# A change to a kernel

A Trainium2 kernel in Tile for eight cores. Each change is traced through the code before it is run; then its result is given, and at the end why.

## The inputs

From the reference program:

~~~python
D_MODEL = 1024
BATCH = 1
SEQ = 256
DEPTH = 2
GRID_W = 64
NA_HEADS = 8
NA_HEAD_DIM = 64
NA_WIDTH = NA_HEADS * NA_HEAD_DIM
NA_KH_MAX = 8
NA_KW = 16
FN_GROUPS = 8
FN_GROUP_DIM = 64
FN_WIDTH = FN_GROUPS * FN_GROUP_DIM
LRU_BLOCKS = 8
LRU_BLOCK_DIM = 64
LRU_WIDTH = LRU_BLOCKS * LRU_BLOCK_DIM
LRU_C = 8.0
CONV_W = 4
CONV_PAD_LEFT = 2
N_BRANCH = 3
BRANCH_WIDTH = 512
SPLITS = [NA_WIDTH, 2 * NA_WIDTH, 3 * NA_WIDTH, 3 * NA_WIDTH + FN_WIDTH,
          3 * NA_WIDTH + FN_WIDTH + LRU_WIDTH, 3 * NA_WIDTH + FN_WIDTH + 2 * LRU_WIDTH]
IN_COLS = 3 * NA_WIDTH + FN_WIDTH + 2 * LRU_WIDTH + N_BRANCH * D_MODEL
D_FF = 3 * D_MODEL
N_EXPERTS = 8
TOP_K = 2
D_FF_EXPERT = D_FF // TOP_K
N_DENSE = (DEPTH + 1) // 2
N_MOE = DEPTH // 2
RMS_EPS = 1e-6
kernel_name = 'hybrid_na_fnet_rglru_moe_encoder'
_drawn_inputs = setup_float32
def setup_float32(seed: int = 0) -> dict:
    key = jax.random.key(0)
    ks = jax.random.split(key, 24)
    f32 = jnp.float32
    def nrm(kk, shape, scale):
        return jax.random.normal(kk, shape, f32) * scale
    a_c = jax.random.uniform(ks[11], (DEPTH, 2, LRU_WIDTH), f32, 0.9, 0.999)
    a_base = a_c ** (1.0 / LRU_C)
    lru_lambda = jnp.log(a_base) - jnp.log1p(-a_base)
    return {
        'x': nrm(ks[0], (BATCH, SEQ, D_MODEL), 1.0),
        'norm_mix_g': 1.0 + nrm(ks[1], (DEPTH, D_MODEL), 0.02),
        'w_in': nrm(ks[2], (DEPTH, D_MODEL, IN_COLS), D_MODEL ** -0.5),
        'b_in': nrm(ks[3], (DEPTH, IN_COLS), 0.02),
        'na_rpb': nrm(ks[4], (DEPTH, NA_HEADS, 2 * NA_KH_MAX - 1, 2 * NA_KW - 1), 0.02),
        'conv_w': nrm(ks[5], (DEPTH, CONV_W, LRU_WIDTH), CONV_W ** -0.5),
        'conv_b': nrm(ks[6], (DEPTH, LRU_WIDTH), 0.02),
        'lru_wa': nrm(ks[7], (DEPTH, 2, LRU_BLOCKS, LRU_BLOCK_DIM, LRU_BLOCK_DIM), LRU_BLOCK_DIM ** -0.5),
        'lru_ba': nrm(ks[8], (DEPTH, 2, LRU_WIDTH), 0.02),
        'lru_wx': nrm(ks[9], (DEPTH, 2, LRU_BLOCKS, LRU_BLOCK_DIM, LRU_BLOCK_DIM), LRU_BLOCK_DIM ** -0.5),
        'lru_bx': nrm(ks[10], (DEPTH, 2, LRU_WIDTH), 0.02),
        'lru_lambda': lru_lambda,
        'w_branch': nrm(ks[12], (DEPTH, N_BRANCH, BRANCH_WIDTH, D_MODEL), BRANCH_WIDTH ** -0.5),
        'w_out': nrm(ks[13], (DEPTH, D_MODEL, D_MODEL), D_MODEL ** -0.5),
        'norm_ffn_g': 1.0 + nrm(ks[14], (DEPTH, D_MODEL), 0.02),
        'ffn_w_gu': nrm(ks[15], (N_DENSE, D_MODEL, 2 * D_FF), D_MODEL ** -0.5),
        'ffn_w_down': nrm(ks[16], (N_DENSE, D_FF, D_MODEL), D_FF ** -0.5),
        'router_w': nrm(ks[17], (N_MOE, D_MODEL, N_EXPERTS), D_MODEL ** -0.5),
        'moe_w_gu': nrm(ks[18], (N_MOE, N_EXPERTS, D_MODEL, 2 * D_FF_EXPERT), D_MODEL ** -0.5),
        'moe_w_down': nrm(ks[19], (N_MOE, N_EXPERTS, D_FF_EXPERT, D_MODEL), D_FF_EXPERT ** -0.5),
        'final_g': 1.0 + nrm(ks[20], (D_MODEL,), 0.02),
    }
def setup_float32(seed=0):
    import zlib
    import numpy as np
    out = dict(_drawn_inputs(seed))
    spreads = {}
    factors = {'na_rpb': 14.599, 'lru_ba': 26.001, 'lru_bx': 7.631, 'final_g': 8.692}
    for name, (base, spread) in spreads.items():
        noise = np.random.default_rng([zlib.crc32(name.encode()), seed]).standard_normal(out[name].shape)
        drawn = base * np.exp(spread * noise) if base else spread * noise
        out[name] = __import__('jax').numpy.asarray(drawn.astype(out[name].dtype))
    for name, factor in factors.items():
        out[name] = (out[name] * factor).astype(out[name].dtype)
    return out
def setup_inputs():
    return {k: jnp.asarray(v).astype(jnp.bfloat16) for k, v in setup_float32(0).items()}
~~~

## The kernel

This version passes the check below. Parts that the changes do not touch are left out, as marked.

~~~python
import contextlib
import numpy as np
import concourse.bass as bass
from concourse import mybir
BF = mybir.dt.bfloat16
F16 = mybir.dt.float16
F32 = mybir.dt.float32
ALU = mybir.AluOpType
AF = mybir.ActivationFunctionType
RG = [list(range(8))]
ALL = ("core_a", "core_b", "hbm")
CAP = 96
def input_shard_spec():
    return {
        "na_rpb": (None, ALL, None, None),
        "conv_w": (None, None, ALL),
        "conv_b": (None, ALL),
        "lru_wa": (None, None, ALL, None, None),
        "lru_wx": (None, None, ALL, None, None),
        "lru_ba": (None, None, ALL),
        "lru_bx": (None, None, ALL),
        "lru_lambda": (None, None, ALL),
# ... lines 23 to 45 left out
def kernel(tc, ins, outs):
    nc = tc.nc
    out = outs[0]
    T = _tables()
    dr = {k: nc.inline_tensor(v, name="tbl_" + k) for k, v in T.items()}
    pid = nc.partition_id()
    with contextlib.ExitStack() as es:
# ... lines 53 to 55 left out
        pp = es.enter_context(tc.psum_pool(name="pp", bufs=7))
        pw = es.enter_context(tc.psum_pool(name="pw", bufs=1))
        def W(shape, dt, name, tag=None):
            return wp.tile(shape, dt, name=name, tag=tag or name)
        def S(shape, dt, name, bufs=1, tag=None):
            return ap.tile(shape, dt, name=name, tag=tag or name, bufs=bufs)
        def PS(shape=(128, 512), dt=F32):
            return pp.tile(list(shape), dt, name="bank", tag="bank")
        es.enter_context(tc.manual_schedule(engines={mybir.EngineType.PE, mybir.EngineType.Pool}))
        sy, sc, ve, po, pe = nc.sync, nc.scalar, nc.vector, nc.gpsimd, nc.tensor
        def after(dma, inst):
            tc.add_manual_dep(dma.ins, inst.ins.name,
                              mybir.DependencyInfo(mybir.DependencyClass.Sync, mybir.DependencyReason.DATA))
# ... lines 69 to 71 left out
        ident = W([128, 128], F16, "ident")
        def where(out_, in_, pattern, base, mult, op, fill=0.0):
            po.affine_select(out=out_, in_=in_, pattern=pattern, compare_op=op, fill=fill, base=base, channel_multiplier=mult)
        where(identb[:], one16[:], [[-1, 128]], 0, 1, ALU.is_equal)
        where(ident[:], one16[:], [[-1, 128]], 0, 1, ALU.is_equal)
        xt = S([128, 2, 1024], BF, "xt", tag="rcv")
        for h in range(2):
            sy.dma_start(out=xt[:, h], in_=ins["x"][0, h * 128:h * 128 + 128, :])
        gn = W([128, 2, 8], BF, "gn")
        sc.dma_start(out=gn[:], in_=ins["norm_mix_g"].rearrange("l (p s) -> p l s", s=8))
        wa = [W([128, 8, 7, 64], BF, f"wa{l}") for l in range(2)]
        wg = [W([128, 8, 3, 128], BF, f"wg{l}") for l in range(2)]
        wb, wo = {}, {}
        SEG = {"q": 0, "k": 1, "v": 2, "uf": 3, "ux": 4, "ug": 5}
        PLACE = [("ux", 0), ("q", 2), ("uf", 3), ("k", 4), ("ug", 5), ("v", 6)]
        win = [ins["w_in"][l].rearrange("(p s) c -> p s c", s=8) for l in range(2)]
        def load_wa(l, nm):
            pl = dict(PLACE)[nm]
            return sy.dma_start(out=wa[l][:, :, pl, :], in_=win[l][:, :, bass.ds(pid * 64 + SEG[nm] * 512, 64)])
        def load_wg(l, k):
            return sy.dma_start(out=wg[l][:, :, k, :], in_=win[l][:, :, bass.ds(pid * 128 + 3072 + k * 1024, 128)])
        def load_wb(l):
            wb[l] = W([128, 3, 4, 128], BF, f"wb{l}", tag="wb")
            return sy.dma_start(out=wb[l][:], in_=ins["w_branch"][l].rearrange("k (p s) c -> p k s c", s=4))
# ... lines 96 to 99 left out
        cb = W([128, 2], BF, "cb")
        lrp = W([128, 3, 2], BF, "lrp")
        def load_lrp(j, nm):
            po.dma_start(out=lrp[:, j, :], in_=ins[nm].rearrange("l a d -> (a d) l"))
        load_lrp(0, "lru_lambda")
        for h in range(2):
            po.dma_start(out=cw[h * 64:h * 64 + 64], in_=ins["conv_w"].rearrange("l t d -> d l t"))
        braw = W([128, 2, 2, 64], BF, "braw")
        for j, nm in enumerate(("lru_wa", "lru_wx")):
            po.dma_start(out=braw[:, j], in_=ins[nm].rearrange("l a o c d -> (a o c) l d"))
        for j, nm in ((1, "lru_ba"), (2, "lru_bx")):
            load_lrp(j, nm)
        brow = W([1, 2, 6, 64], BF, "brow")
        load_wa(0, "ux")
        sy.dma_start(out=brow[:, 0], in_=ins["b_in"][0:1, 0:3072].rearrange("o (g r) -> o g r", g=6)[:, :, bass.ds(pid * 64, 64)])
        for nm in ("q", "uf", "k"):
            load_wa(0, nm)
        for h in range(2):
# ... lines 118 to 121 left out
        def load_rb(l):
            return sy.dma_start(out=rb[:, l], in_=bass.AP(rpt, l * 465 + 4 * 31 - 48, [[1, 64], [31, 7], [1, 64]]))
# ... lines 124 to 126 left out
        sy.dma_start(out=dft[:], in_=dr["dft"][:, :])
# ... lines 128 to 133 left out
        for j, nm in enumerate(("norm_ffn_g", "norm_mix_g")):
# ... lines 135 to 156 left out
        fg = W([128, 128], BF, "fg")
# ... lines 158 to 178 left out
        late += [lambda: sy.dma_start(out=fg[:], in_=ins["final_g"][bass.ds(pid * 128, 128)].rearrange("(o c) -> o c", o=1).to_broadcast([128, 128]))]
        def release(n, inst):
            for _ in range(n):
                if late:
                    after(late.pop(0)(), inst)
        ones = W([128, 128], BF, "ones")
        ve.memset(ones[:], 1.0)
        ones32 = W([128, 128], F32, "ones32")
        ve.memset(ones32[:], 1.0)
        row1 = W([128, 256], F16, "row1")
        ve.memset(row1[:], 1.0)
        half = W([128, 2], F32, "half")
        ve.memset(half[:], -0.5)
        gnf = W([128, 8], F32, "gnf")
        ve.tensor_copy(gnf[:], gn[:, 0, :])
        uxp = S([128, 259], F16, "uxp")
        ve.memset(uxp[:], 0.0)
        uxb = W([128, 2, 259], F16, "uxb")
        ve.memset(uxb[:], 0.0)
        bd = W([128, 2, 2, 128], BF, "bd")
        ve.memset(bd[:], 0.0)
        def behind(second, first):
            tc.add_manual_dep(second.ins, first.ins.name,
                              mybir.DependencyInfo(mybir.DependencyClass.NoSync, mybir.DependencyReason.DATA))
        turn = [0]
        st = {}
        def entry(*dsts):
            turn[0] += 1
            cm = tc.collective(replica_groups=RG, shared_outs=list(dsts), sems=len(dsts), stream=("even", "odd")[turn[0] % 2])
            return cm, cm.__enter__()
        def bcast(*jobs, entered=None):
            cm, cc = entered or entry(*[j[0] for j in jobs])
            incs = []
            for i, (dst, src, pattern, sizes, form) in enumerate(jobs):
                incs.append(cc.remote_dma_broadcast_einops(dst, src, remote_sem=cc.sems[i], sizes=sizes, **{form: pattern}))
            for i, j in enumerate(jobs):
                cc.wait_inc(cc.sems[i], incs[i], acquire=[j[0]])
            cm.__exit__(None, None, None)
        def r_cols(ssum):
            ms = S([128, 2], F32, "ms")
            ims = ve.tensor_scalar(ms[:], ssum, 1.0 / 1024, 1e-6, ALU.mult, ALU.add)
            rc = S([128, 2], F32, "rc")
            po.tensor_tensor(rc[:], ms[:], half[:], ALU.pow)
            return ms, rc, ims
        def r_diag(ms, rc, want_rms):
            dr_ = S([128, 2, 128], F32, "dr")
            for h in range(2):
                st["dr"] = ve.tensor_scalar(dr_[:, h, :], ident[:], rc[:, h:h + 1], None, ALU.mult)
            if not want_rms:
                return dr_, None
            rm_ = S([128, 2], F32, "rmsc")
            ve.tensor_tensor(rm_[:], ms[:], rc[:], ALU.mult)
            dm = S([128, 2, 128], F16, "dm")
            for h in range(2):
                ve.tensor_scalar(dm[:, h, :], ident[:], rm_[:, h:h + 1], None, ALU.mult)
            return dr_, dm
        def r_spread(dr_):
            pr = PS()
            pe.matmul(pr[:, 0:256], ones32[:], dr_[:].rearrange("p a b -> p (a b)"), start=True, stop=True)
            r = S([128, 256], F32, "r")
            sc.activation(r[:], pr[:, 0:256], AF.Copy)
            return pr, r
        def residual(pds, hown, gcol, n, mm, meanwhile=None):
            hn = S([128, 256], F32, "hown", bufs=2)
            sso = S([128, 2], F32, "sso")
            xg = S([128, 2, 8, 128], F16, "xg", bufs=2)
            pss = PS()
            jobs = []
            sqs = []
            for t in range(2):
                mm(t)
                tok = slice(t * 128, t * 128 + 128)
                ve.scalar_tensor_tensor(hn[:, tok], pds[t][:, 0:128], 0.5, hown[:, tok], ALU.mult, ALU.add)
                x16 = S([128, 128], F16, f"x16{t}", bufs=2)
                ve.tensor_scalar(x16[:], hn[:, tok], gcol, None, ALU.mult)
                sq = S([128, 128], BF, f"sqo{t}")
                sc.activation(sq[:], hn[:, tok], AF.Square)
                sqs.append(sq)
                jobs.append((xg[:, t], x16[:], "R (d s) f -> S (R d) s f", {"s": 8}, "repeat"))
            fill(x16[:], 2, 128)
            for t in range(2):
                pe.matmul(pss[:, t:t + 1], sqs[t][:], ones[:, 0:1], start=True, stop=True)
            release(n, ve.tensor_copy(sso[:], pss[:, 0:2]))
            ssa = S([128, 8, 2], F32, "ssa")
            jobs.append((ssa[:], sso[:], "R p f -> S p R f", None, "repeat"))
            bcast(*jobs)
            if meanwhile is not None:
                meanwhile()
                fill(x16[:], 6, 128)
            else:
                fill(x16[:], 12, 128)
            ssum = S([128, 2], F32, "ssum")
            ve.tensor_reduce(ssum[:], ssa[:].rearrange("p r h -> p h r"), axis=mybir.AxisListType.X, op=ALU.add)
            return xg, ssum, hn
        scrap = pw.tile([128, 512], F32, name="scrap")
        def fill(src, n, w=256):
            for _ in range(n):
                pe.matmul(scrap[:, 0:w], ident[0:src.shape[0], :], src, start=True, stop=True)
        def mixer(l, xg, rcs, st, gcol, n0, n1, n2, n3, hook):
            w = wa[l]
            ms, rc, _ = rcs
            def half(ps, c0, t, stop=False):
                for s in range(8):
                    lh = w[:, s, c0:c0 + 2, :].rearrange("p a b -> p (a b)")
                    i_ = pe.matmul(ps[:, t * 128:t * 128 + 128], lh, xg[:, t, s, :], start=(t == 0 and s == 0), stop=(stop and t == 1 and s == 7))
                return i_
            def whole(ps, c0, stop=False):
                for s in range(8):
                    lh = w[:, s, c0:c0 + 2, :].rearrange("p a b -> p (a b)")
                    i_ = pe.matmul(ps[:, 0:256], lh, xg[:, :, s, :], start=(s == 0), stop=(stop and s == 7))
                return i_
            def close(ps, c0):
                lh = brep[:, l, c0:c0 + 2, :].rearrange("p a b -> p (a b)")
                for h in range(2):
                    pe.matmul(ps[:, h * 128:h * 128 + 128], lh, dm[:, h, :], start=False, stop=(h == 1))
            def value(h):
                for s in range(8):
                    pe.matmul(pv[:, h, 0:64], xg[:, h, s, :], w[:, s, 6, :], start=(s == 0), stop=(s == 7))
            p3 = PS()
            pc = PS()
            release(n0, whole(p3, 0, True) if l == 0 else half(p3, 0, 0))
            def conv(src, first):
                for t in range(4):
                    pe.matmul(pc[:, 0:256], dg[:, l, t, :], src[:, t:t + 256], start=(first and t == 0), stop=(not first and t == 3))
            if l == 0:
                drd, dm = rr0
                prep_cols(0)
                pr, r = r_spread(drd)
                hook(0)
                ve.tensor_tensor(uxp[0:64, 2:258], p3[0:64, 0:256], r[0:64], ALU.mult)
                ve.tensor_tensor(uxp[64:128, 256:0:-1], p3[64:128, 0:256], r[64:128], ALU.mult)
                p1 = PS()
                whole(p1, 2)
                close(p1, 2)
                conv(uxb[:, 0], True)
                p2 = PS()
                whole(p2, 4)
                close(p2, 4)
                hook(1)
                conv(uxp, False)
                pv = PS((128, 2, 256))
                value(0)
                value(1)
            else:
                p1 = PS()
                half(p1, 2, 0)
                pv = PS((128, 2, 256))
                value(0)
                half(p3, 0, 1, True)
                p3s = S([128, 256], F32, "p3s")
                sc.activation(p3s[:], p3[:, 0:256], AF.Copy)
                conv(uxb[:, 1], True)
                drd, dm = r_diag(ms, rc, True)
                pr, r = r_spread(drd)
                half(p1, 2, 1)
                close(p1, 2)
                p2 = PS()
                whole(p2, 4)
                close(p2, 4)
                ve.tensor_tensor(uxp[0:64, 2:258], p3s[0:64], pr[0:64, 0:256], ALU.mult)
                ve.tensor_tensor(uxp[64:128, 256:0:-1], p3s[64:128], pr[64:128, 0:256], ALU.mult)
                conv(uxp, False)
                value(1)
            vt = S([128, 2, 64], F16, "vt")
            for h in range(2):
                sc.activation(vt[:, h, :], pv[:, h, 0:64], AF.Copy, scale=rc[:, h:h + 1])
            qf = S([128, 256], F16, "qf")
            iqf = ve.tensor_tensor(qf[:], p1[:, 0:256], r[:], ALU.mult)
            if l == 0:
                behind(ve.tensor_copy(cbf[:], cb[:]), iqf)
            c = S([128, 256], F16, "c")
            ve.tensor_scalar(c[:], pc[:, 0:256], cbf[:, l:l + 1], None, ALU.add)
            kg = S([128, 256], F16, "kg")
            ve.tensor_tensor(kg[:], p2[:, 0:256], r[:], ALU.mult)
            prr = PS((128, 2, 256))
            for j in range(2):
                pe.matmul(prr[:, j, :], bd[:, j, l, :], c[:], start=True, stop=True)
            yAB = S([128, 4, 2, 256], F16, "yAB")
            yC = S([128, 4, 256], F16, "yC")
# ... lines 358 to 368 left out
            tg = S([128, 256], F32, "tg")
            sc.activation(tg[64:128], u2[64:128], AF.Tanh, scale=0.7978845608028654)
            pS = PS((128, 2, 256))
            for qt in range(2):
                pe.matmul(pS[:, qt, :], qf[0:64, qt * 128:qt * 128 + 128], kg[0:64, :], start=True, stop=True)
            sm = S([128, 2, 256], F32, "sm")
            mx = S([128, 2], F32, "mx")
            for qt in range(2):
                j = 2 - 2 * qt
                ve.tensor_tensor_reduce(sm[:, qt, :], pS[:, qt, :], bias8[:, l, j:j + 4, :].rearrange("p a b -> p (a b)"), 1.0, -3e38, ALU.add, ALU.max, mx[:, qt:qt + 1])
            nm = S([128, 2], F32, "nm")
            pr_ = S([128, 2, 256], F16, "pr_")
# ... lines 381 to 425 left out
            mul = S([128, 256], F32, "mul")
            imul = sc.activation(mul[:], om[:], AF.Sqrt, scale=0.25)
            iy = sc.activation(yab[:, 1, :], pB[0:64, 0:256], AF.Copy)
            behind(iy, imul)
            iy2 = sc.activation(yab[:, 0, :], py[0:64, 0:256], AF.Identity, bias=bv[:, l:l + 1])
            behind(iy2, iy)
            gl = S([128, 256], F32, "gl")
            behind(ve.scalar_tensor_tensor(gl[64:128], tg[64:128], 1.0, u, ALU.add, ALU.mult), ip)
            bt = S([128, 256], F32, "bt")
            ve.tensor_tensor(bt[:], mul[:], ic[:], ALU.mult)
# ... lines 436 to 450 left out
            for k in range(3):
                behind(sc.activation(gt[:, k, :], gs[:, k, :], AF.Tanh, scale=0.5, bias=bgh[:, l, k:k + 1]), iy2)
            fill(hs[:], 6)
            pk = [PS((128, 4, 128)) for t in range(2)]
            pk2 = PS((128, 4, 128))
            mall = S([128, 2, 8, 128], F16, "mall")
            m = S([128, 2, 3, 128], F16, "m")
            def branch(t, k):
                for s in range(4):
                    rhs = yC[:, s, t * 128:t * 128 + 128] if k == 2 else yAB[:, s, k, t * 128:t * 128 + 128]
                    dst = pk2[:, t, :] if k == 2 else pk[t][:, k, :]
                    pe.matmul(dst, wb[l][:, k, s, :], rhs, start=(s == 0), stop=(s == 3))
            for t in range(2):
                tok = slice(t * 128, t * 128 + 128)
                branch(t, 0)
                branch(t, 1)
                ve.scalar_tensor_tensor(m[:, t, 0:2], gt[:, 0:2, tok], 1.0, pk[t][:, 0:2, :], ALU.add, ALU.mult)
                im = ve.tensor_tensor(m[:, t, 0, :], m[:, t, 0, :], m[:, t, 1, :], ALU.add)
            jobs = []
            for t in range(2):
                tok = slice(t * 128, t * 128 + 128)
                branch(t, 2)
                behind(ve.scalar_tensor_tensor(m[:, t, 2], gt[:, 2, tok], 1.0, pk2[:, t, :], ALU.add, ALU.mult), im)
                im = ve.tensor_tensor(m[:, t, 0, :], m[:, t, 0, :], m[:, t, 2, :], ALU.add)
                jobs.append((mall[:, t], m[:, t, 0, :], "R (d s) f -> S (R d) s f", {"s": 8}, "repeat"))
            release(n2, im)
            bcast(*jobs)
            fill(m[:, 0, 0, :], 20, 128)
            pds = [PS() for t in range(2)]
            def mm(t):
                for s in range(8):
                    pe.matmul(pds[t][:, 0:128], wo[l][:, s, :], mall[:, t, s, :], start=(s == 0), stop=(s == 7))
            return residual(pds, st["hown"], gcol(), n3, mm)
        ssum = S([128, 2], F32, "ssum")
        sqj = S([128, 1024], BF, "sqj", tag="part")
        for h in range(2):
            isq = sc.activation(sqj[:], xt[:, h, :], AF.Square, accum_out=ssum[:, h:h + 1])
        rcs0 = r_cols(ssum[:])
        xg = S([128, 2, 8, 128], F16, "xg", bufs=2)
        def spin(n):
            for _ in range(n):
                pe.matmul(scrap[:, 0:128], ones[:], ones[:], start=True, stop=True)
        spin(24)
        SB = ((0, 1, 2), (3, 4, 5), (6, 7))
        pxs = [PS((128, 4, 2, 128), BF) for _ in SB]
        for h in range(2):
            for px, ss_ in zip(pxs, SB):
                for k, s in enumerate(ss_):
                    pe.transpose(px[:, k, h, :], xt[:, h, s:1024:8], identb[:])
        spin(12)
        for b, (px, ss_) in enumerate(zip(pxs, SB)):
            for k, s in enumerate(ss_):
                if b == 2:
                    behind(sc.activation(xg[:, :, s, :], px[:, k], AF.Copy, scale=gnf[:, s:s + 1]), isq)
                else:
                    ie = ve.tensor_scalar(xg[:, :, s, :], px[:, k], gnf[:, s:s + 1], None, ALU.mult)
                    if b:
                        behind(ie, rcs0[2])
        lf = W([128, 2], F32, "lf")
        neg = W([128, 2], F32, "neg")
        ab = W([128, 2], F32, "ab")
# ... lines 512 to 514 left out
        def softplus_head():
            ve.tensor_copy(lf[:], lrp[:, 0, :])
            ve.tensor_scalar(neg[:], lf[:], -1.0, None, ALU.mult)
            ve.tensor_tensor(ab[:], lf[:], neg[:], ALU.min)
            ve.tensor_scalar(sp4[:], neg[:], 0.0, 4.0, ALU.max, ALU.mult)
            ew = W([128, 2], F32, "ew")
            sc.activation(ew[:], ab[:], AF.Exp)
            den = W([128, 2], F32, "den")
            ve.tensor_scalar(den[:], ew[:], 2.0, None, ALU.add)
            return ew, den
        def softplus_tail(ew, den):
            ve.reciprocal(den[:], den[:])
            ve.tensor_tensor(sv[:], ew[:], den[:], ALU.mult)
            s2 = W([128, 2], F32, "s2")
            ve.tensor_tensor(s2[:], sv[:], sv[:], ALU.mult)
            poly = W([128, 2], F32, "poly")
            ve.tensor_scalar(poly[:], s2[:], 1.0 / 15, None, ALU.mult)
            for cc in (13, 11, 9, 7, 5, 3):
                ve.scalar_tensor_tensor(poly[:], poly[:], 1.0 / cc, s2[:], ALU.add, ALU.mult)
            ve.scalar_tensor_tensor(poly[:], poly[:], 1.0, sv[:], ALU.add, ALU.mult)
            ve.scalar_tensor_tensor(sp4[:], poly[:], 8.0, sp4[:], ALU.mult, ALU.add)
            ve.tensor_scalar(nsp4[:], sp4[:], -1.0, None, ALU.mult)
        softplus_tail(*softplus_head())
        rr0 = r_diag(rcs0[0], rcs0[1], True)
        cwf = W([128, 2, 4], F16, "cwf")
        po.tensor_copy(cwf[0:64], cw[0:64])
        po.tensor_copy(cwf[64:128], cw[64:128, :, ::-1])
        dg = W([128, 2, 4, 128], F16, "dg")
        def make_dg(l):
            return ve.tensor_tensor(dg[:, l], ident[:].rearrange("p (o c) -> p o c", o=1).to_broadcast([128, 4, 128]),
                                    cwf[:, l, :].rearrange("p (t o) -> p t o", o=1).to_broadcast([128, 4, 128]), ALU.mult)
        ve.tensor_copy(wa[0][:, :, 1, :], wa[0][:, :, 0, :])
        behind(make_dg(0), st["dr"])
        for a in range(2):
            po.tensor_copy(bd[a * 64:a * 64 + 64, :, :, a * 64:a * 64 + 64], braw[a * 64:a * 64 + 64])
        cbf = W([128, 2], F32, "cbf")
        lbh = W([128, 3, 2], F32, "lbh")
        po.tensor_scalar(lbh[:], lrp[:], 0.5, None, ALU.mult)
        bgh = W([128, 2, 3], F32, "bgh")
        brep = W([128, 2, 7, 64], BF, "brep")
        bias8 = W([128, 2, 6, 64], F32, "bias8")
        bv = W([64, 2], F32, "bv")
        def prep_cols(l):
            pbx = PS()
            for h in range(2):
                pe.matmul(pbx[h * 64:h * 64 + 64, 0:1], brow[0:1, l, SEG["ux"], :], ones[0:1, 0:1], start=True, stop=True)
            pe.matmul(pbx[0:64, 1:2], brow[0:1, l, SEG["v"], :], ones[0:1, 0:1], start=True, stop=True)
            bux = S([128, 1], F32, "bux")
            behind(ve.tensor_copy(bux[:], pbx[:, 0:1]), st["dr"])
            ve.tensor_copy(bv[:, l:l + 1], pbx[0:64, 1:2])
            for lo, hi, o in ((0, 64, 2), (64, 128, 1)):
                ve.tensor_scalar(uxb[lo:hi, l, o:o + 256], row1[lo:hi], bux[lo:hi], None, ALU.mult)
        def prep_bias(l):
            pb = PS()
            for nm, pl in PLACE + [("ux", 1)]:
                pe.matmul(pb[:, pl * 64:pl * 64 + 64], ones[0:1, :], brow[0:1, l, SEG[nm], :], start=True, stop=True)
            sc.activation(brep[:, l].rearrange("p a b -> p (a b)"), pb[:, 0:448], AF.Copy)
        def prep_rpb(l):
            prb = PS((128, 8, 64))
            for h in range(2):
                pe.matmul(prb[h * 64:h * 64 + 64, 0:6, :].rearrange("p a b -> p (a b)"), flip[:], rb[:, l, 1 - h:7 - h, :].rearrange("p a b -> p (a b)"), start=True, stop=True)
            ve.scalar_tensor_tensor(bias8[:, l], prb[:, 0:6, :], 8.0, msk[:].rearrange("p (o c) -> p o c", o=1).to_broadcast([128, 6, 64]), ALU.mult, ALU.add)
        gow = W([128, 2, 2], F32, "gow")
        def hook0(i):
            if i == 0:
                prep_bias(0)
                where(flip[:], one16[0:64, 0:64], [[1, 64]], -63, 1, ALU.is_equal)
                po.tensor_scalar(ii[:].rearrange("p a b -> p (a b)"), ident[:], 0.5, None, ALU.mult)
                po.memset(msk[:], 0.0)
                for h in range(2):
                    ph = slice(h * 64, h * 64 + 64)
                    where(msk[ph, 0:48], msk[ph, 0:48], [[1, 48]], 8, -1, ALU.is_ge, -1e30)
                    where(msk[ph, 16:64], msk[ph, 16:64], [[-1, 48]], -8, 1, ALU.is_gt, -1e30)
                po.tensor_scalar(ncds[:], cds[:], -1.0, None, ALU.mult)
            elif i == 1:
                prep_rpb(0)
            else:
                hown = S([128, 256], F32, "hown", bufs=2)
                px = PS((128, 4, 256), BF)
                for h in range(2):
                    pe.transpose(px[:, 0, h * 128:h * 128 + 128], xt[:, h, bass.ds(pid * 128, 128)], identb[:])
                behind(ve.tensor_copy(hown[:], px[:, 0, :]), st["yc"])
                po.tensor_copy(gow[:], gor[:])
                po.tensor_scalar(bgh[:], bgr[:], 0.5, None, ALU.mult)
                st["hown"] = hown
        xg, ssum, hown = mixer(0, xg, rcs0, st, lambda: gow[:, 0, 0:1], 2, 2, 1, 9, hook0)
        ms, rc, _ = r_cols(ssum[:])
        acts = []
        jobs = []
        for i in range(3):
            pgu = PS((128, 2, 256))
# ... lines 606 to 632 left out
        pds = [PS() for t in range(2)]
        for i in range(2):
            for t in range(2):
                for s in range(8):
                    pe.matmul(pds[t][:, 0:128], fdn[:, s, i, :], acts[i][:, s, t * 128:t * 128 + 128], start=(i == 0 and s == 0), stop=False)
        def mm(t):
            for s in range(8):
                pe.matmul(pds[t][:, 0:128], fdn[:, s, 2, :], acts[2][:, s, t * 128:t * 128 + 128], start=False, stop=(s == 7))
        def next_layer():
            prep_cols(1)
            prep_bias(1)
            prep_rpb(1)
            behind(make_dg(1), im)
            behind(ve.tensor_copy(wa[1][:, :, 1, :], wa[1][:, :, 0, :]), im)
        xg, ssum, hown = residual(pds, hown, gow[:, 1, 1:2], 14, mm, next_layer)
        st["hown"] = hown
        xg, ssum, hown = mixer(1, xg, r_cols(ssum[:]), st, lambda: gow[:, 0, 1:2], 0, 3, 2, 2, lambda i: None)
        ms, rc, ims = r_cols(ssum[:])
        pl = PS((128, 2, 256))
        for h in range(2):
            for s in range(8):
# ... lines 654 to 666 left out
        lo = S([128, 2, 8], F32, "lo")
# ... lines 668 to 686 left out
        def combine():
# ... lines 688 to 693 left out
            ve.tensor_tensor(d[:], d[:], mk[:], ALU.mult)
        def gather(c0):
            pg = S([128, 2, CAP], F16, "pg")
            for h in range(2):
# ... lines 698 to 712 left out
            return xsel
        def scatter_matrix(c0, tag="pct"):
            pcw = S([128, 2, CAP], F16, "pcw")
            ppc = PS((128, 1024), F16)
# ... lines 717 to 736 left out
        def expert_down(ae, pct, put):
            pys = [PS() for _ in range(4)]
            for e, span in [(0, range(6)), (1, range(6))] + [(e, (i,)) for i in range(6, 12) for e in range(2)]:
                for i in span:
                    for q in range(2):
                        o = e * 512 + q * 256
                        pe.matmul(pys[2 * e + q][0:CAP, 0:256], ae[:, i, :], mdn[i][:, o:o + 256], start=(i == 0), stop=(i == 11))
            for e in range(2):
                ye = S([128, 512], F16, "ye", bufs=2)
                sc.activation(ye[0:CAP, 0:256], pys[2 * e][0:CAP, 0:256], AF.Copy)
                ve.tensor_copy(ye[0:CAP, 256:512], pys[2 * e + 1][0:CAP, 0:256])
                for h in range(2):
                    pq = PS()
                    pe.matmul(pq[:], pct[0:CAP, h * 128:h * 128 + 128], ye[0:CAP, :], start=True, stop=True)
                    put(e, h, pq)
        xsel = gather(0)
        combine()
        h16 = S([128, 256], F16, "h16")
# ... lines 755 to 758 left out
        rcm = S([128, 8, 256], F16, "rcm", tag="rcv")
        def cols(t):
            return t[:].rearrange("p (a b) -> p a b", b=128)
        def put_copy(e, h, pq):
            if h:
                sc.activation(parts[:, 4 * e:4 * e + 4, h, :], cols(pq), AF.Copy)
            else:
                ve.tensor_copy(parts[:, 4 * e:4 * e + 4, h, :], cols(pq))
        pz = PS()
        ET = mybir.EngineType
        n_own = nc.values_load(cnt[0:1, 0:1], engines=[ET.PE, ET.Activation, ET.DVE, ET.Pool, ET.SP], min_val=0, max_val=256)
        def put_add(e, h, pq):
            ve.tensor_tensor(parts[:, 4 * e:4 * e + 4, h, :], cols(pq), parts[:, 4 * e:4 * e + 4, h, :], ALU.add)
# ... lines 772 to 778 left out
        with arm.Else():
            expert_down(ae, pct, put_copy)
        bcast((rcm[:], parts[:].rearrange("p s h d -> p s (h d)"), "R p S f -> S p R f", None, "rearrange"))
        for h in range(2):
            pe.matmul(pz[:, h * 128:h * 128 + 128], h16[:, h * 128:h * 128 + 128], ident[:], start=(h == 0), stop=False)
        for q in range(8):
            pe.matmul(pz[:, 0:256], ident[:], rcm[:, q, :], start=False, stop=(q == 7))
        zs = S([128, 2], F32, "zs")
        zz = S([128, 2, 128], F32, "zz")
        zf = S([128, 2, 128], F16, "zf")
        sc.activation(zz[:, 0, :], pz[:, 0:128], AF.Square, accum_out=zs[:, 0:1])
        for h in range(2):
            ve.tensor_tensor(zf[:, h, :], pz[:, h * 128:h * 128 + 128], fg[:], ALU.mult)
        sc.activation(zz[:, 1, :], pz[:, 128:256], AF.Square, accum_out=zs[:, 1:2])
        zall = S([128, 2, 8, 128], F16, "zall", tag="mall")
        zsa = S([128, 8, 2], F32, "zsa")
        ov = out[0].rearrange("(h p) f -> h p f", h=2)
# ... lines 796 to 812 left out
~~~

## The check

Each version is built for the chip and then run in the instruction-level simulator with its race detector on. The run must end, and the outputs must be finite and agree with the reference within bounds. A version can fail by a data race, a semaphore race, a deadlock, NaN or inf, wrong values, a read of memory that it has not written, or a refusal by the build. The simulator fills memory that was never written with NaN and refuses most reads of bytes that still belong to an earlier tile. Tile gives a tile its slot at its first write; tiles of one tag take their slots in the order in which the code first writes them, while other ready work may be reordered; a deadlock over slots is found when the kernel is built. The race detector takes semaphore waits and drains, with what follows from them, as order. Queue order serves between TensorE's matmuls and transposes, except in the row-tile case below; on another engine it does not order a compute instruction's write after an earlier compute instruction's read, whatever the distance. It also counts as data races, when nothing orders them, two engines on one PSUM bank and 32-partition quadrant, reads included; two matmuls from different row tiles of one tiling mode into one bank and quadrant; and two Pool instructions in which different Q7 cores both read or both write the same 16 partitions, the cores being counted from each operand's start partition. A wait on an engine's compute instruction covers its earlier compute instructions. Most reads of SBUF or PSUM bytes last written under another tensor's name are refused, padding included.

## Change 1, to the kernel above

~~~diff
--- before.py
+++ after.py
@@ -78,7 +78,7 @@
         for h in range(2):
             sy.dma_start(out=xt[:, h], in_=ins["x"][0, h * 128:h * 128 + 128, :])
         gn = W([128, 2, 8], BF, "gn")
-        sc.dma_start(out=gn[:], in_=ins["norm_mix_g"].rearrange("l (p s) -> p l s", s=8))
+        sy.dma_start(out=gn[:], in_=ins["norm_mix_g"].rearrange("l (p s) -> p l s", s=8))
         wa = [W([128, 8, 7, 64], BF, f"wa{l}") for l in range(2)]
         wg = [W([128, 8, 3, 128], BF, f"wg{l}") for l in range(2)]
         wb, wo = {}, {}
@@ -107,8 +107,6 @@
         braw = W([128, 2, 2, 64], BF, "braw")
         for j, nm in enumerate(("lru_wa", "lru_wx")):
             po.dma_start(out=braw[:, j], in_=ins[nm].rearrange("l a o c d -> (a o c) l d"))
-        for j, nm in ((1, "lru_ba"), (2, "lru_bx")):
-            load_lrp(j, nm)
         brow = W([1, 2, 6, 64], BF, "brow")
         load_wa(0, "ux")
         sy.dma_start(out=brow[:, 0], in_=ins["b_in"][0:1, 0:3072].rearrange("o (g r) -> o g r", g=6)[:, :, bass.ds(pid * 64, 64)])
@@ -185,16 +183,12 @@
         ve.memset(ones[:], 1.0)
         ones32 = W([128, 128], F32, "ones32")
         ve.memset(ones32[:], 1.0)
-        row1 = W([128, 256], F16, "row1")
-        ve.memset(row1[:], 1.0)
         half = W([128, 2], F32, "half")
         ve.memset(half[:], -0.5)
         gnf = W([128, 8], F32, "gnf")
         ve.tensor_copy(gnf[:], gn[:, 0, :])
         uxp = S([128, 259], F16, "uxp")
         ve.memset(uxp[:], 0.0)
-        uxb = W([128, 2, 259], F16, "uxb")
-        ve.memset(uxb[:], 0.0)
         bd = W([128, 2, 2, 128], BF, "bd")
         ve.memset(bd[:], 0.0)
         def behind(second, first):
@@ -214,9 +208,7 @@
             for i, j in enumerate(jobs):
                 cc.wait_inc(cc.sems[i], incs[i], acquire=[j[0]])
             cm.__exit__(None, None, None)
-        def r_cols(ssum):
-            ms = S([128, 2], F32, "ms")
-            ims = ve.tensor_scalar(ms[:], ssum, 1.0 / 1024, 1e-6, ALU.mult, ALU.add)
+        def r_pow(ms, ims):
             rc = S([128, 2], F32, "rc")
             po.tensor_tensor(rc[:], ms[:], half[:], ALU.pow)
             return ms, rc, ims
@@ -258,7 +250,7 @@
             fill(x16[:], 2, 128)
             for t in range(2):
                 pe.matmul(pss[:, t:t + 1], sqs[t][:], ones[:, 0:1], start=True, stop=True)
-            release(n, ve.tensor_copy(sso[:], pss[:, 0:2]))
+            release(n, ve.tensor_scalar(sso[:], pss[:, 0:2], 1.0 / 1024, 1e-6 / 8, ALU.mult, ALU.add))
             ssa = S([128, 8, 2], F32, "ssa")
             jobs.append((ssa[:], sso[:], "R p f -> S p R f", None, "repeat"))
             bcast(*jobs)
@@ -267,9 +259,9 @@
                 fill(x16[:], 6, 128)
             else:
                 fill(x16[:], 12, 128)
-            ssum = S([128, 2], F32, "ssum")
-            ve.tensor_reduce(ssum[:], ssa[:].rearrange("p r h -> p h r"), axis=mybir.AxisListType.X, op=ALU.add)
-            return xg, ssum, hn
+            ms = S([128, 2], F32, "ms")
+            ims = ve.tensor_reduce(ms[:], ssa[:].rearrange("p r h -> p h r"), axis=mybir.AxisListType.X, op=ALU.add)
+            return xg, r_pow(ms, ims), hn
         scrap = pw.tile([128, 512], F32, name="scrap")
         def fill(src, n, w=256):
             for _ in range(n):
@@ -277,15 +269,15 @@
         def mixer(l, xg, rcs, st, gcol, n0, n1, n2, n3, hook):
             w = wa[l]
             ms, rc, _ = rcs
-            def half(ps, c0, t, stop=False):
+            def half(ps, c0, t):
                 for s in range(8):
                     lh = w[:, s, c0:c0 + 2, :].rearrange("p a b -> p (a b)")
-                    i_ = pe.matmul(ps[:, t * 128:t * 128 + 128], lh, xg[:, t, s, :], start=(t == 0 and s == 0), stop=(stop and t == 1 and s == 7))
+                    i_ = pe.matmul(ps[:, t * 128:t * 128 + 128], lh, xg[:, t, s, :], start=(t == 0 and s == 0), stop=False)
                 return i_
-            def whole(ps, c0, stop=False):
+            def whole(ps, c0):
                 for s in range(8):
                     lh = w[:, s, c0:c0 + 2, :].rearrange("p a b -> p (a b)")
-                    i_ = pe.matmul(ps[:, 0:256], lh, xg[:, :, s, :], start=(s == 0), stop=(stop and s == 7))
+                    i_ = pe.matmul(ps[:, 0:256], lh, xg[:, :, s, :], start=(s == 0), stop=False)
                 return i_
             def close(ps, c0):
                 lh = brep[:, l, c0:c0 + 2, :].rearrange("p a b -> p (a b)")
@@ -293,61 +285,54 @@
                     pe.matmul(ps[:, h * 128:h * 128 + 128], lh, dm[:, h, :], start=False, stop=(h == 1))
             def value(h):
                 for s in range(8):
-                    pe.matmul(pv[:, h, 0:64], xg[:, h, s, :], w[:, s, 6, :], start=(s == 0), stop=(s == 7))
+                    pe.matmul(pv[:, h, 0:64], xg[:, h, s, :], w[:, s, 6, :], start=(h == 0 and s == 0), stop=False)
+            def close_value():
+                for h in range(2):
+                    pe.matmul(pv[:, h, 0:64], dm[:, h, :], brep[:, l, 6, :], start=False, stop=(h == 1))
+            def conv():
+                pc = PS()
+                for h, sl, fl in ((0, slice(2, 258), slice(0, 64)), (1, slice(256, 0, -1), slice(64, 128))):
+                    ve.tensor_tensor(uxp[fl, sl], p3[fl, 0:256], r[fl], ALU.mult)
+                for t in range(4):
+                    pe.matmul(pc[:, 0:256], dg[:, l, t, :], uxp[:, t:t + 256], start=(t == 0), stop=(t == 3))
+                return pc
             p3 = PS()
-            pc = PS()
-            release(n0, whole(p3, 0, True) if l == 0 else half(p3, 0, 0))
-            def conv(src, first):
-                for t in range(4):
-                    pe.matmul(pc[:, 0:256], dg[:, l, t, :], src[:, t:t + 256], start=(first and t == 0), stop=(not first and t == 3))
+            p1 = PS()
+            p2 = PS()
+            pv = PS((128, 2, 256))
             if l == 0:
                 drd, dm = rr0
-                prep_cols(0)
+                release(n0, whole(p3, 0))
+                prep_bias(0)
                 pr, r = r_spread(drd)
+                close(p3, 0)
                 hook(0)
-                ve.tensor_tensor(uxp[0:64, 2:258], p3[0:64, 0:256], r[0:64], ALU.mult)
-                ve.tensor_tensor(uxp[64:128, 256:0:-1], p3[64:128, 0:256], r[64:128], ALU.mult)
-                p1 = PS()
                 whole(p1, 2)
                 close(p1, 2)
-                conv(uxb[:, 0], True)
-                p2 = PS()
+                pc = conv()
+                hook(1)
                 whole(p2, 4)
                 close(p2, 4)
-                hook(1)
-                conv(uxp, False)
-                pv = PS((128, 2, 256))
-                value(0)
-                value(1)
             else:
-                p1 = PS()
-                half(p1, 2, 0)
-                pv = PS((128, 2, 256))
-                value(0)
-                half(p3, 0, 1, True)
-                p3s = S([128, 256], F32, "p3s")
-                sc.activation(p3s[:], p3[:, 0:256], AF.Copy)
-                conv(uxb[:, 1], True)
+                for t in range(2):
+                    i_ = half(p3, 0, t)
+                    half(p1, 2, t)
+                    half(p2, 4, t)
+                    if t == 0:
+                        release(n0, i_)
+                        value(0)
                 drd, dm = r_diag(ms, rc, True)
                 pr, r = r_spread(drd)
-                half(p1, 2, 1)
+                close(p3, 0)
                 close(p1, 2)
-                p2 = PS()
-                whole(p2, 4)
                 close(p2, 4)
-                ve.tensor_tensor(uxp[0:64, 2:258], p3s[0:64], pr[0:64, 0:256], ALU.mult)
-                ve.tensor_tensor(uxp[64:128, 256:0:-1], p3s[64:128], pr[64:128, 0:256], ALU.mult)
-                conv(uxp, False)
                 value(1)
-            vt = S([128, 2, 64], F16, "vt")
-            for h in range(2):
-                sc.activation(vt[:, h, :], pv[:, h, 0:64], AF.Copy, scale=rc[:, h:h + 1])
-            qf = S([128, 256], F16, "qf")
-            iqf = ve.tensor_tensor(qf[:], p1[:, 0:256], r[:], ALU.mult)
-            if l == 0:
-                behind(ve.tensor_copy(cbf[:], cb[:]), iqf)
+                close_value()
+                pc = conv()
             c = S([128, 256], F16, "c")
             ve.tensor_scalar(c[:], pc[:, 0:256], cbf[:, l:l + 1], None, ALU.add)
+            qf = S([128, 256], F16, "qf")
+            ve.tensor_tensor(qf[:], p1[:, 0:256], r[:], ALU.mult)
             kg = S([128, 256], F16, "kg")
             ve.tensor_tensor(kg[:], p2[:, 0:256], r[:], ALU.mult)
             prr = PS((128, 2, 256))
@@ -371,6 +356,13 @@
             pS = PS((128, 2, 256))
             for qt in range(2):
                 pe.matmul(pS[:, qt, :], qf[0:64, qt * 128:qt * 128 + 128], kg[0:64, :], start=True, stop=True)
+            if l == 0:
+                value(0)
+                value(1)
+                close_value()
+            vt = S([128, 2, 64], F16, "vt")
+            for h in range(2):
+                sc.activation(vt[:, h, :], pv[:, h, 0:64], AF.Copy, scale=rc[:, h:h + 1])
             sm = S([128, 2, 256], F32, "sm")
             mx = S([128, 2], F32, "mx")
             for qt in range(2):
@@ -427,7 +419,7 @@
             imul = sc.activation(mul[:], om[:], AF.Sqrt, scale=0.25)
             iy = sc.activation(yab[:, 1, :], pB[0:64, 0:256], AF.Copy)
             behind(iy, imul)
-            iy2 = sc.activation(yab[:, 0, :], py[0:64, 0:256], AF.Identity, bias=bv[:, l:l + 1])
+            iy2 = sc.activation(yab[:, 0, :], py[0:64, 0:256], AF.Copy)
             behind(iy2, iy)
             gl = S([128, 256], F32, "gl")
             behind(ve.scalar_tensor_tensor(gl[64:128], tg[64:128], 1.0, u, ALU.add, ALU.mult), ip)
@@ -452,27 +444,32 @@
                 behind(sc.activation(gt[:, k, :], gs[:, k, :], AF.Tanh, scale=0.5, bias=bgh[:, l, k:k + 1]), iy2)
             fill(hs[:], 6)
             pk = [PS((128, 4, 128)) for t in range(2)]
-            pk2 = PS((128, 4, 128))
+            pk2 = [PS() for t in range(2)]
             mall = S([128, 2, 8, 128], F16, "mall")
             m = S([128, 2, 3, 128], F16, "m")
+            toks = [slice(t * 128, t * 128 + 128) for t in range(2)]
             def branch(t, k):
                 for s in range(4):
-                    rhs = yC[:, s, t * 128:t * 128 + 128] if k == 2 else yAB[:, s, k, t * 128:t * 128 + 128]
-                    dst = pk2[:, t, :] if k == 2 else pk[t][:, k, :]
+                    rhs = yC[:, s, toks[t]] if k == 2 else yAB[:, s, k, toks[t]]
+                    dst = pk2[t][:, 0:128] if k == 2 else pk[t][:, k, :]
                     pe.matmul(dst, wb[l][:, k, s, :], rhs, start=(s == 0), stop=(s == 3))
             for t in range(2):
-                tok = slice(t * 128, t * 128 + 128)
                 branch(t, 0)
                 branch(t, 1)
-                ve.scalar_tensor_tensor(m[:, t, 0:2], gt[:, 0:2, tok], 1.0, pk[t][:, 0:2, :], ALU.add, ALU.mult)
-                im = ve.tensor_tensor(m[:, t, 0, :], m[:, t, 0, :], m[:, t, 1, :], ALU.add)
-            jobs = []
-            for t in range(2):
-                tok = slice(t * 128, t * 128 + 128)
-                branch(t, 2)
-                behind(ve.scalar_tensor_tensor(m[:, t, 2], gt[:, 2, tok], 1.0, pk2[:, t, :], ALU.add, ALU.mult), im)
-                im = ve.tensor_tensor(m[:, t, 0, :], m[:, t, 0, :], m[:, t, 2, :], ALU.add)
-                jobs.append((mall[:, t], m[:, t, 0, :], "R (d s) f -> S (R d) s f", {"s": 8}, "repeat"))
+            branch(0, 2)
+            branch(1, 2)
+            def gated(t):
+                return ve.scalar_tensor_tensor(m[:, t, 0:2], gt[:, 0:2, toks[t]], 1.0, pk[t][:, 0:2, :], ALU.add, ALU.mult)
+            def gated2(t):
+                return ve.scalar_tensor_tensor(m[:, t, 2], gt[:, 2, toks[t]], 1.0, pk2[t][:, 0:128], ALU.add, ALU.mult)
+            def add(t, k):
+                return ve.tensor_tensor(m[:, t, 0, :], m[:, t, 0, :], m[:, t, k, :], ALU.add)
+            im = gated(0)
+            for step in (lambda: gated(1), lambda: add(0, 1), lambda: gated2(0), lambda: add(1, 1), lambda: add(0, 2), lambda: gated2(1), lambda: add(1, 2)):
+                nxt = step()
+                behind(nxt, im)
+                im = nxt
+            jobs = [(mall[:, t], m[:, t, 0, :], "R (d s) f -> S (R d) s f", {"s": 8}, "repeat") for t in range(2)]
             release(n2, im)
             bcast(*jobs)
             fill(m[:, 0, 0, :], 20, 128)
@@ -483,9 +480,13 @@
             return residual(pds, st["hown"], gcol(), n3, mm)
         ssum = S([128, 2], F32, "ssum")
         sqj = S([128, 1024], BF, "sqj", tag="part")
-        for h in range(2):
-            isq = sc.activation(sqj[:], xt[:, h, :], AF.Square, accum_out=ssum[:, h:h + 1])
-        rcs0 = r_cols(ssum[:])
+        sqk = S([128, 1024], BF, "sqk", tag="mall")
+        isq = sc.activation(sqj[:], xt[:, 0, :], AF.Square, accum_out=ssum[:, 0:1])
+        ve.tensor_tensor_reduce(sqk[:], xt[:, 1, :], xt[:, 1, :], 1.0, 0.0, ALU.mult, ALU.add, ssum[:, 1:2])
+        ms0 = S([128, 2], F32, "ms")
+        rcs0 = r_pow(ms0, ve.tensor_scalar(ms0[:], ssum[:], 1.0 / 1024, 1e-6, ALU.mult, ALU.add))
+        for j, nm in ((1, "lru_ba"), (2, "lru_bx")):
+            load_lrp(j, nm)
         xg = S([128, 2, 8, 128], F16, "xg", bufs=2)
         def spin(n):
             for _ in range(n):
@@ -497,15 +498,14 @@
             for px, ss_ in zip(pxs, SB):
                 for k, s in enumerate(ss_):
                     pe.transpose(px[:, k, h, :], xt[:, h, s:1024:8], identb[:])
-        spin(12)
+        spin(2)
         for b, (px, ss_) in enumerate(zip(pxs, SB)):
             for k, s in enumerate(ss_):
-                if b == 2:
+                if b == 0 or s == 6:
                     behind(sc.activation(xg[:, :, s, :], px[:, k], AF.Copy, scale=gnf[:, s:s + 1]), isq)
                 else:
                     ie = ve.tensor_scalar(xg[:, :, s, :], px[:, k], gnf[:, s:s + 1], None, ALU.mult)
-                    if b:
-                        behind(ie, rcs0[2])
+                    behind(ie, rcs0[2])
         lf = W([128, 2], F32, "lf")
         neg = W([128, 2], F32, "neg")
         ab = W([128, 2], F32, "ab")
@@ -536,34 +536,25 @@
             ve.tensor_scalar(nsp4[:], sp4[:], -1.0, None, ALU.mult)
         softplus_tail(*softplus_head())
         rr0 = r_diag(rcs0[0], rcs0[1], True)
-        cwf = W([128, 2, 4], F16, "cwf")
+        cwf = W([128, 2, 4], F32, "cwf")
         po.tensor_copy(cwf[0:64], cw[0:64])
         po.tensor_copy(cwf[64:128], cw[64:128, :, ::-1])
         dg = W([128, 2, 4, 128], F16, "dg")
         def make_dg(l):
-            return ve.tensor_tensor(dg[:, l], ident[:].rearrange("p (o c) -> p o c", o=1).to_broadcast([128, 4, 128]),
-                                    cwf[:, l, :].rearrange("p (t o) -> p t o", o=1).to_broadcast([128, 4, 128]), ALU.mult)
+            for t in range(4):
+                idg = sc.activation(dg[:, l, t, :], ident[:], AF.Copy, scale=cwf[:, l, t:t + 1])
+            return idg
         ve.tensor_copy(wa[0][:, :, 1, :], wa[0][:, :, 0, :])
-        behind(make_dg(0), st["dr"])
+        make_dg(0)
         for a in range(2):
             po.tensor_copy(bd[a * 64:a * 64 + 64, :, :, a * 64:a * 64 + 64], braw[a * 64:a * 64 + 64])
         cbf = W([128, 2], F32, "cbf")
+        po.tensor_copy(cbf[:], cb[:])
         lbh = W([128, 3, 2], F32, "lbh")
         po.tensor_scalar(lbh[:], lrp[:], 0.5, None, ALU.mult)
         bgh = W([128, 2, 3], F32, "bgh")
         brep = W([128, 2, 7, 64], BF, "brep")
         bias8 = W([128, 2, 6, 64], F32, "bias8")
-        bv = W([64, 2], F32, "bv")
-        def prep_cols(l):
-            pbx = PS()
-            for h in range(2):
-                pe.matmul(pbx[h * 64:h * 64 + 64, 0:1], brow[0:1, l, SEG["ux"], :], ones[0:1, 0:1], start=True, stop=True)
-            pe.matmul(pbx[0:64, 1:2], brow[0:1, l, SEG["v"], :], ones[0:1, 0:1], start=True, stop=True)
-            bux = S([128, 1], F32, "bux")
-            behind(ve.tensor_copy(bux[:], pbx[:, 0:1]), st["dr"])
-            ve.tensor_copy(bv[:, l:l + 1], pbx[0:64, 1:2])
-            for lo, hi, o in ((0, 64, 2), (64, 128, 1)):
-                ve.tensor_scalar(uxb[lo:hi, l, o:o + 256], row1[lo:hi], bux[lo:hi], None, ALU.mult)
         def prep_bias(l):
             pb = PS()
             for nm, pl in PLACE + [("ux", 1)]:
@@ -577,7 +568,6 @@
         gow = W([128, 2, 2], F32, "gow")
         def hook0(i):
             if i == 0:
-                prep_bias(0)
                 where(flip[:], one16[0:64, 0:64], [[1, 64]], -63, 1, ALU.is_equal)
                 po.tensor_scalar(ii[:].rearrange("p a b -> p (a b)"), ident[:], 0.5, None, ALU.mult)
                 po.memset(msk[:], 0.0)
@@ -597,8 +587,8 @@
                 po.tensor_copy(gow[:], gor[:])
                 po.tensor_scalar(bgh[:], bgr[:], 0.5, None, ALU.mult)
                 st["hown"] = hown
-        xg, ssum, hown = mixer(0, xg, rcs0, st, lambda: gow[:, 0, 0:1], 2, 2, 1, 9, hook0)
-        ms, rc, _ = r_cols(ssum[:])
+        xg, rcs, hown = mixer(0, xg, rcs0, st, lambda: gow[:, 0, 0:1], 2, 2, 1, 9, hook0)
+        ms, rc, _ = rcs
         acts = []
         jobs = []
         for i in range(3):
@@ -639,15 +629,14 @@
             for s in range(8):
                 pe.matmul(pds[t][:, 0:128], fdn[:, s, 2, :], acts[2][:, s, t * 128:t * 128 + 128], start=False, stop=(s == 7))
         def next_layer():
-            prep_cols(1)
             prep_bias(1)
             prep_rpb(1)
-            behind(make_dg(1), im)
+            make_dg(1)
             behind(ve.tensor_copy(wa[1][:, :, 1, :], wa[1][:, :, 0, :]), im)
-        xg, ssum, hown = residual(pds, hown, gow[:, 1, 1:2], 14, mm, next_layer)
+        xg, rcs, hown = residual(pds, hown, gow[:, 1, 1:2], 14, mm, next_layer)
         st["hown"] = hown
-        xg, ssum, hown = mixer(1, xg, r_cols(ssum[:]), st, lambda: gow[:, 0, 1:2], 0, 3, 2, 2, lambda i: None)
-        ms, rc, ims = r_cols(ssum[:])
+        xg, rcs, hown = mixer(1, xg, rcs, st, lambda: gow[:, 0, 1:2], 0, 3, 2, 2, lambda i: None)
+        ms, rc, ims = rcs
         pl = PS((128, 2, 256))
         for h in range(2):
             for s in range(8):
@@ -764,7 +753,10 @@
                 sc.activation(parts[:, 4 * e:4 * e + 4, h, :], cols(pq), AF.Copy)
             else:
                 ve.tensor_copy(parts[:, 4 * e:4 * e + 4, h, :], cols(pq))
-        pz = PS()
+        def own_rows(h):
+            pe.matmul(pz[h][:, 0:128], h16[:, h * 128:h * 128 + 128], ident[:], start=True, stop=False)
+        pz = [scrap]
+        own_rows(0)
         ET = mybir.EngineType
         n_own = nc.values_load(cnt[0:1, 0:1], engines=[ET.PE, ET.Activation, ET.DVE, ET.Pool, ET.SP], min_val=0, max_val=256)
         def put_add(e, h, pq):
@@ -779,17 +771,18 @@
         with arm.Else():
             expert_down(ae, pct, put_copy)
         bcast((rcm[:], parts[:].rearrange("p s h d -> p s (h d)"), "R p S f -> S p R f", None, "rearrange"))
-        for h in range(2):
-            pe.matmul(pz[:, h * 128:h * 128 + 128], h16[:, h * 128:h * 128 + 128], ident[:], start=(h == 0), stop=False)
-        for q in range(8):
-            pe.matmul(pz[:, 0:256], ident[:], rcm[:, q, :], start=False, stop=(q == 7))
+        pz.append(PS())
+        for h in range(2):
+            if h:
+                own_rows(1)
+            for q in range(8):
+                pe.matmul(pz[h][:, 0:128], ident[:], rcm[:, q, h * 128:h * 128 + 128], start=False, stop=(q == 7))
         zs = S([128, 2], F32, "zs")
         zz = S([128, 2, 128], F32, "zz")
         zf = S([128, 2, 128], F16, "zf")
-        sc.activation(zz[:, 0, :], pz[:, 0:128], AF.Square, accum_out=zs[:, 0:1])
-        for h in range(2):
-            ve.tensor_tensor(zf[:, h, :], pz[:, h * 128:h * 128 + 128], fg[:], ALU.mult)
-        sc.activation(zz[:, 1, :], pz[:, 128:256], AF.Square, accum_out=zs[:, 1:2])
+        for h in range(2):
+            sc.activation(zz[:, h, :], pz[h][:, 0:128], AF.Square, accum_out=zs[:, h:h + 1])
+            ve.tensor_tensor(zf[:, h, :], pz[h][:, 0:128], fg[:], ALU.mult)
         zall = S([128, 2, 8, 128], F16, "zall", tag="mall")
         zsa = S([128, 8, 2], F32, "zsa")
         ov = out[0].rearrange("(h p) f -> h p f", h=2)
~~~

### Trace

1. The hunks, in order.
   - The `gn` load moves from `sc` to `sy`.
   - Loads of `lrp[:, 1]` and `lrp[:, 2]` move behind the first `pow`.
   - `row1` and `uxb` go.
   - `r_cols` becomes `r_pow`; the mean and epsilon move into `sso`.
   - The mixer gets new `half`, `whole`, `value`, `close_value` and `conv`; banks `p3`, `p1`, `p2`, `pv`, `pr`, `pc` are reordered, and `p3s` goes.
   - `vt` moves behind `pS`; `bv` goes.
   - `pk2` becomes two banks, with a DVE chain of eight operations.
   - The first sum of squares is split over ACT and DVE, with `sqk` in tag "mall".
   - `xg` evacuation is split anew.
   - `cwf` becomes F32 and `make_dg` goes to ACT; `cbf` is copied on Pool.
   - `pz` becomes `scrap` plus one bank.

2. DMA moves. `gn` has one reader path, `ve.tensor_copy(gnf[:], gn[:, 0, :])`, and later reads of that tile; its queue does not matter. `softplus_head` reads only `lrp[:, 0, :]`, loaded at the top. `lbh` reads all of `lrp`, and the moved `load_lrp(j, nm)` calls stand above it. Pool issues them after `pow`, which waits on ACT and DVE, which wait on `xt` from `sy`. Nothing there waits on Pool's later work, so there is no cycle.

3. RMS sums. Each core sends `pss/1024 + 1e-6/8`. The reduce over 8 ranks gives sum/1024 + 1e-6, which is the old `ms`. `ims` is now the `tensor_reduce`, a DVE instruction. The "ms" tag has one slot: `ms0` is read by `pow` and `r_diag`, both finished long before the first `residual` writes the next. The next `ms` likewise follows the previous readers in program order.

4. First sum of squares. ACT writes `ssum[:, 0:1]` and DVE writes `ssum[:, 1:2]`, so the bytes are disjoint. The call `ve.tensor_tensor_reduce(sqk[:], xt[:, 1, :], xt[:, 1, :], 1.0, 0.0, ALU.mult, ALU.add, ssum[:, 1:2])` has the argument order of the `sm` call, with start value 0 instead of -3e38. Does bf16 output trip an accumulation check? The accumulator output is F32, as with the ACT form that writes bf16 `sqj`; the DVE computes in fp32 by the Trainium skill on the Vector engine. No printed line shows a builder rule for this form, so a small doubt stays. Both inputs start at partition 0.

5. Slot of `sqk`. It is 1024*2 = 2048 bytes in a tag whose `mall` is 2*8*128*2 = 4096, so the slot does not grow. `sqk` is written first and never read. `mall` is written whole by the broadcast over t = 0, 1, so no byte is read under the old name. Could a peer write `mall` while `sqk` is still being written? The collective lists `mall` in `shared_outs`, and the same entry already guards reuse of that slot between layers 0 and 1.

6. `xg` evacuation. Bank `px` number 2 is now read by ACT (s = 6) and by DVE (s = 7). Unordered, two readers on one bank and quadrant would be a conflict. They are reads of one PSUM tile, and Tile serialises two engines on one bank within a tensor. Every s from 0 to 7 is still written: 0, 1, 2, 6 on ACT and 3, 4, 5, 7 on DVE. The `behind` edges each join instructions of one engine.

7. Bias into `p3`. `brep[:, l, 0:2]` holds `ux` twice, because `prep_bias` covers places 0, 2, 3, 4, 5, 6 and 1 in 448 columns. `close(p3, 0)` adds bias*rms, and `conv` multiplies by `r`, so the bias arrives once. The old `uxb` path convolved the same bias over the same index ranges, 2..257 and 256..1, so the zero padding stays unbiased. For layer 0 `prep_bias(0)` precedes the close; for layer 1 `next_layer` does. The closures are defined before `mixer` is called.

8. `conv`. Each DVE product reads `p3` in PSUM and `r` in SBUF, so only one input is in PSUM. Partition slices 0:64 and 64:128 agree for all operands. `uxp` was zeroed once, and both layers overwrite exactly the same 256 columns per half. Layer 1's write after layer 0's matmul reads is ordered by Tile. The four taps start at t = 0 and stop at t = 3.

9. `value`. Only h = 0, s = 0 has `start`, in one bank with columns 0:64 and 256:320. By the Trainium skill on PSUM, that start clears the bits of the whole bank, so h = 1, s = 0 overwrites and s = 1..7 add. The old per-h start at h = 1 would have cleared h = 0's bits before `close_value`; the new flags avoid that. `close_value` adds `dm.T @ brep[:, l, 6, :]` = rms*bias per token. `vt` scales by `rc`, giving value plus bias. Attention weights that sum to one make that equal to the removed `bv`; the normalising lines are left out, but the old bias was added to `py` at evacuation, just ahead of its use.

10. `half`, `p1`, `p2`. In layer 1 the starts are t = 0, s = 0 only; t = 1 lands on cleared bits in columns 128:256 and overwrites. `close` ends both halves. Interleaving p3, p1, p2 and pv is harmless, as they are four banks.

11. Bank slots. Layer 0 first writes run px0, px1, px2, p3, pb, pr, p1; then pc needs a px slot (freed by evacuation), prb and p2 take the others, and prr takes a slot after p3 is consumed. pv now comes after pS; by then pb, pr and pc need only ACT or DVE reads whose inputs PE has already issued. Layer 1 holds pv from t = 0 to after pS: p3, p1, p2, pv, pr, pc, prr make seven, and pS can reuse p3 after `conv`, or pr after `r`. Lines between prr and pS are partly left out. No visible wait points to a later PE instruction.

12. Branches. The order is pk0, pk1, pk2[0], pk2[1]: four live instead of three. Their DVE consumers depend on `gt` and on these matmuls only. The chain gated(0), gated(1), add(0,1), gated2(0), add(1,1), add(0,2), gated2(1), add(1,2) respects every data dependence, so no cycle; then `release(n2, im)` hangs on the last add. `pds` can take slots freed by that chain.

13. `cwf`, `dg`, `cbf`. `cwf` as F32 is a [128,1] scale, as `gnf` is. dg is ident times the tap, the same F16 value. `po.tensor_copy(cbf[:], cb[:])` now runs early: is `cb` loaded before it? Its load is among left-out lines; `cb` is allocated with the head loads, and line 117 opens an h loop like that of `cw`. Its bytes are on 128 partitions from 0.

14. `pz`. `own_rows(0)` writes `scrap[:, 0:128]` with start and leaves the group open over the conditional. A `fill` or `spin` in between would overwrite it. `expert_down`, the `put` functions and the broadcast of `rcm` contain none; lines 772 to 778 and the gather parts are partly left out. Then eight matmuls add ranks 0..7. `pz[1]` opens after the broadcast with its own start and gets the same eight. ACT and DVE read each bank through one tile, so Tile orders them, and a later fill of `scrap` waits on those reads.

15. Weighing. No printed line yields a certain fault: bias algebra, start flags, tags and bank order all close. The riskiest new access is the open accumulation in `scrap` across the branches, closed by the absence of any `fill` in the printed `expert_down` and broadcast. Residual doubt lies with the bf16 `tensor_tensor_reduce` output and the unseen load of `cb`. The forecast is a pass.

Verdict before the run: it passes the check (chance of passing: 77 in 100).

### Result

The version passed the check.

## Why change 1 passed

A near version deadlocked:

~~~text
concourse.bass_interp.DeadlockException: Deadlock detected!
Tile bank_1683 (needed by I-1682, BassTileConditionalBlock from kernel.py::763) is waiting for a slot of tag 'bank' (without tag= or offset=, a tile's tag is its name) of pool 'pp' (bufs=7); only 2 of that tag's slots are held (by bank_1664, bank_1665), but this control-flow block can't start until as many are free as its body uses.
If the tiles on a line above must be live at the same time, raise bufs= for their tag or give some of them another tag.
[cut]
~~~

From that version to this one:

~~~diff
--- before.py
+++ after.py
@@ -754,7 +754,8 @@
             else:
                 ve.tensor_copy(parts[:, 4 * e:4 * e + 4, h, :], cols(pq))
-        pz = [PS() for h in range(2)]
-        for h in range(2):
+        def own_rows(h):
             pe.matmul(pz[h][:, 0:128], h16[:, h * 128:h * 128 + 128], ident[:], start=True, stop=False)
+        pz = [scrap]
+        own_rows(0)
         ET = mybir.EngineType
         n_own = nc.values_load(cnt[0:1, 0:1], engines=[ET.PE, ET.Activation, ET.DVE, ET.Pool, ET.SP], min_val=0, max_val=256)
@@ -771,5 +772,8 @@
             expert_down(ae, pct, put_copy)
         bcast((rcm[:], parts[:].rearrange("p s h d -> p s (h d)"), "R p S f -> S p R f", None, "rearrange"))
-        for h in range(2):
+        pz.append(PS())
+        for h in range(2):
+            if h:
+                own_rows(1)
             for q in range(8):
                 pe.matmul(pz[h][:, 0:128], ident[:], rcm[:, q, h * 128:h * 128 + 128], start=False, stop=(q == 7))
~~~

The place most easily broken is `pz`, which both versions open for the core's own rows before the conditional that follows `n_own`. The message states the rule: a control-flow block cannot start until as many slots of its tag are free as its body uses. The pool `pp` has `bufs=7`, and only 2 slots of tag `bank` were held, by `bank_1664` and `bank_1665`, so 5 were free and the body needs more. In the near version the line `pz = [PS() for h in range(2)]`, with both own-row matmuls before the block, opens two accumulations that only the matmuls after the block finish. The message counts two held banks, and the lines that differ move only these two, so the held banks are these.

The passing version has `pz = [scrap]` and `own_rows(0)`. `scrap` comes from pool `pw`, so it takes no `bank` slot. `pz.append(PS())` and `own_rows(1)` come after the broadcast, so `pz` holds no `bank` slot across the block. The kernel before change 1 called `pz = PS()` above the block but first wrote `pz` after the broadcast. A tile takes its slot at its first write, so that `pz` held no slot across the block either.

The open group in `scrap` also stays intact: the printed `expert_down`, the `put` functions and the broadcast contain no `fill`, and `own_rows(0)` starts the group that the eight `rcm` matmuls complete.

On a chip. No chip run of this version is shown, and a pass in the simulator leaves that open.

The trace in hindsight. The forecast was right, but the deciding constraint was missed. Step 14 guards `scrap` against `fill` and never counts `bank` slots across the conditional; step 11 counts slots only in the mixer. Step 11's order of first writes in layer 0, from px0 to p2, agrees with the printed code. Step 15's "closed by the absence of any `fill`" names only what keeps the accumulation intact; that the block can start at all rests on `scrap` being in pool `pw`, which the step does not mention. Steps 9, 13 and 14 lean on left-out lines, as marked. The pass settles, in the simulator, the doubts about the bf16 `tensor_tensor_reduce` and the load of `cb`.

To carry over. When an accumulator is opened before a Tile conditional and finished after it, count the tag's slots held across the block against what the block's body uses, and check that nothing in between writes the bank that is kept.
